# A change to a kernel

A Trainium2 kernel in Tile. Each change is traced through the code before it is run; then its result is given, and at the end why.

## The inputs

From the reference program:

~~~python
D_MODEL = 1024
BATCH = 1
SEQ = 256
DEPTH = 2
N_EVEN = (DEPTH + 1) // 2
N_ODD = DEPTH // 2
A_QK_DIM = 64
A_V_DIM = 2 * A_QK_DIM
A_WIDTH = D_MODEL // 2
A_HEADS = A_WIDTH // A_V_DIM
ROPE_DIM = A_QK_DIM // 4
ROPE_THETA = 500000.0
Q_BLOCK = 128
B_WIDTH = D_MODEL // 2
B_HEADS = 8
B_HEAD_DIM = B_WIDTH // B_HEADS
CONV_WIDTH = 4
LRU_C = 8.0
IN_WIDTH = 3 * A_WIDTH + 2 * B_WIDTH
POOL_WINDOWS = (2, 4, 8, 16)
POOL_GROUPS = len(POOL_WINDOWS)
POOL_GROUP_DIM = D_MODEL // POOL_GROUPS
FFN_DIM = 2816
N_EXPERTS = 8
TOP_K = 2
EXPERT_DIM = 3584
NORM_EPS = 1e-6
SUBLN_EPS = 1e-5
DEPTH_2 = 1
GRID_W = 64
CTX_LEN = 256
CHUNK = 64
F_TINY = 1e-30
DN_HEADS = 4
DN_DK = 128
DN_DV = 128
DN_QK = DN_HEADS * DN_DK
DN_V = DN_HEADS * DN_DV
CONV_K = 3
HG_HEADS = 4
HG_DK = 128
HG_DV = 128
HG_K = HG_HEADS * HG_DK
HG_V = HG_HEADS * HG_DV
N_GROUPS = 4
EXPERTS_PER_GROUP = 8
N_EXPERTS_2 = N_GROUPS * EXPERTS_PER_GROUP
TOP_K_IN_GROUP = 2
D_EXPERT = D_MODEL // 2
MOE_BLOCK = 128
def setup_inputs(seed=0):
    out = dict(first_inputs(seed))
    for name, value in second_inputs(seed + 1).items():
        if name != "x":
            out[name + "_2"] = value
    return out
def setup_inputs(seed=0):
    import zlib
    import numpy as np
    out = dict(_drawn_inputs(seed))
    spreads = {}
    factors = {'rg_ba': 8.0,
     'rg_bx': 8.0,
     'ctx_2': 4.888,
     'c_ctx_2': 8.0,
     'b_ada_2': 3.017,
     'g_mix_2': 8.0,
     'g_ffn_2': 5.401,
     'g_final_2': 7.408,
     'dn_norm_g_2': 8.0,
     'hg_norm_g_2': 8.0,
     'b_router_grp_2': 8.0,
     'b_router_exp_2': 35.772}
    for name, (base, spread) in spreads.items():
        noise = np.random.default_rng([zlib.crc32(name.encode()), seed]).standard_normal(out[name].shape)
        drawn = base * np.exp(spread * noise) if base else spread * noise
        out[name] = jnp.asarray(drawn.astype(out[name].dtype))
    for name, factor in factors.items():
        out[name] = (out[name] * factor).astype(out[name].dtype)
    return out
~~~

## The kernel

This version passes the check below. Parts that the changes do not touch are left out, as marked.

~~~python
import math
from itertools import chain, islice
from contextlib import ExitStack, contextmanager, nullcontext
import numpy as np
import concourse.bass as bass
import concourse.tile as tile
from concourse import mybir
F32 = mybir.dt.float32
F32R = mybir.dt.float32r
BF16 = mybir.dt.bfloat16
I32 = mybir.dt.int32
U32 = mybir.dt.uint32
# ... lines 13 to 16 left out
PSUM = bass.MemoryType.PSUM
# ... lines 18 to 44 left out
def pack_params(I):
    rows = np.zeros((256, 128), np.float32)
    for n, k in COLS:
        rows[COFF[n]:COFF[n] + k] = np.asarray(I[n]).reshape(k, 128)
    brow = np.concatenate([np.asarray(I[n]).reshape(-1) for n, _ in BROWS])
    return {"colrows": rows, "brow": np.ascontiguousarray(brow)}
# ... lines 51 to 79 left out
    slots = np.concatenate([np.arange(64)] + [np.arange(64, 96)] * 4 + [np.arange(64)])[None, :]
# ... lines 81 to 100 left out
    live, due = True, 0.0
# ... lines 102 to 116 left out
def share(main, side, n, cost):
    live, due = True, 0.0
    for _ in main:
        due += n
        while live and due > 0:
            c = cost()
            live = next(side, side) is not side
            due -= 1 + cost() - c
        yield
    if live:
        yield from side
# ... lines 128 to 130 left out
    def tile(self, shape, dt, name=None, tag=None, bufs=None):
        tag, bufs = self.tags.get(name, (tag or name, bufs))
        return self.p.tile(shape, dt, name=name, tag=tag, bufs=bufs)
class Kern:
    def __init__(self, tc, A):
        self.tc, self.nc, self.A = tc, tc.nc, A
        self.ring, self.turn = [], 0
        self.rows = 0
# ... lines 139 to 145 left out
    def pool(self, name, bufs=1, space=None, side=None, tags=None):
        kw = {} if space is None else {"space": space}
        if side:
            kw["side"] = side
        with self.tc.tile_pool(name=name, bufs=bufs, reuse_waits="tile", **kw) as p:
            yield TagPool(p, tags or {})
    def ps(self, tag):
        bufs, = [b for t, b in self.ps_tags if t == tag]
        return self.psp.tile([128, 512], F32, name="ps_" + tag, tag=tag, bufs=bufs)
    def turn_to(self, more=(), without=(), front=()):
        t = self.turn % len(self.ring) if self.ring else 0
        ring = [z for z in self.ring[t:] + self.ring[:t] if z not in without]
        self.ring, self.turn = [*front, *ring, *more], 0
    @contextmanager
    def slots_w(self, name, n):
        with self.pool(name, side="right") as p:
            new = [(p, f"{name}{j}") for j in range(n)]
            self.turn_to(new)
            yield
            self.turn_to(without=new)
    def setup(self):
# ... lines 167 to 174 left out
        rows = c.tile([128, 2, 128], F32, name="rows")
        nc.sync.dma_start(rows, A["colrows"].rearrange("(j p) f -> p j f", p=128))
# ... lines 177 to 192 left out
        with self.pool("ps0", space=PSUM) as pp:
            p = pp.tile([128, 512], F32, name="pcols")
            for j in range(2):
                nc.tensor.transpose(p[:, 128 * j:128 * j + 128], rows[:, j], self.ident)
# ... lines 197 to 248 left out
    def wslot(self):
        pool, tag = self.ring[self.turn % len(self.ring)]
        self.turn += 1
        return pool.tile([128, 2048], F32, name="w", tag=tag)
    def wload(self, src, slot=None):
        w = self.wslot() if slot is None else slot
# ... lines 255 to 271 left out
    def mm(self, out, l, r, start, stop):
        self.rows += int(np.prod(r.shape[1:])) * (4 if r.dtype == F32 else 1)
        return self.nc.tensor.matmul(out, lhsT=l, rhs=r, start=start, stop=stop, skip_group_check=True)
    def proj_tok(self, sp, w, ncol, xh, xl, accs, k0, nk, first, last):
        w = w.rearrange("p k f -> p (k f)")
        per = 1024 // ncol
        for kp in range(0, nk, per):
            m = min(per, nk - kp)
            hi, lo = self.split(sp, w[:, kp * ncol:(kp + m) * ncol], m * ncol)
            for t in range(2):
                s = slice(t * 128, t * 128 + 128)
                for kk in range(m):
                    k = kp + kk
                    a, b = hi[:, kk * ncol:(kk + 1) * ncol], lo[:, kk * ncol:(kk + 1) * ncol]
                    st, en = first and k == 0, last and k == nk - 1
# ... lines 287 to 369 left out
    def mixer(self):
# ... lines 371 to 377 left out
        mp = self.mix
        if True:
# ... lines 380 to 384 left out
            yield from self.to_T(xn, xh, xl, self.col("ln_mix_even", 0, 8), ("mm", "acc"))
# ... lines 386 to 400 left out
            def xgb():
                for j, nm in ((3, "xb"), (4, "gb")):
                    accs = [self.ps("acc"), self.ps("acc")]
                    for c2 in range(2):
                        w = self.wload(wi[:, :, j * 512 + 256 * c2:j * 512 + 256 * c2 + 256])
                        yield from self.proj_T(mp, w, 2, xh, xl, accs[c2:])
                    rec.send((nm, accs))
            def qkv():
                for j, nm in ((0, "q"), (1, "k"), (2, "v")):
                    accs = [self.ps("acc"), self.ps("acc")]
                    for kh in range(2):
                        w = self.wload(wi[:, 4 * kh:4 * kh + 4, j * 512:(j + 1) * 512])
                        yield from self.proj_tok(mp, w, 512, xh, xl, accs, 4 * kh, 4, kh == 0, kh == 1)
# ... lines 414 to 422 left out
            yield from xgb()
            yield from weave(qkv(), rec, 4)
# ... lines 425 to 429 left out
            for f in range(2):
                accs = [self.ps("acc"), self.ps("acc")]
                for k in (4, 0):
                    w = self.wload(wo[:, k:k + 4, f * 512:f * 512 + 512])
                    yield from self.proj_tok(mp, w, 512, ch, cl, accs, k, 4, k == 4, k == 0)
# ... lines 435 to 440 left out
            for t in range(2):
                last = nc.vector.tensor_scalar(self.dg[:, t], self.ident, self.rms(p1, ss, t), None, op0=ALU.mult)
            self.hold = sq, last
# ... lines 444 to 449 left out
    def proj_tok2(self, sp, w, nk, xh, xl, accs, k0, first, last):
        for k in range(nk):
            hi, lo = self.split(sp, w[:, k])
            for t in range(2):
                s = slice(t * 128, t * 128 + 128)
                st, en = first and k == 0, last and k == nk - 1
# ... lines 456 to 579 left out
    def attention(self, mp, ch, cl):
# ... lines 581 to 641 left out
        yield from pipeline([unit(hd) for hd in range(4)], 2)
    def ffn(self):
# ... lines 644 to 648 left out
        wd = A["ffn_wd"].rearrange("b (k p) f -> p (b k) f", p=128)
# ... lines 650 to 656 left out
        F = 2816
        with self.pool("ffn") as fp:
            groups = [(f, min(512, F - f)) for f in range(0, F, 512)]
            pend = None
            def up(f0, n):
# ... lines 662 to 665 left out
                for c2 in range(len(pg)):
                    g = self.wload(wg[:, :, f0 + 256 * c2:f0 + 256 * c2 + 256])
                    yield from self.proj_T(fp, g, 2, xh, xl, pg[c2:])
# ... lines 669 to 673 left out
                for c2 in range(len(pu)):
                    u = self.wload(wu[:, :, f0 + 256 * c2:f0 + 256 * c2 + 256])
                    yield from self.proj_T(fp, u, 2, xh, xl, pu[c2:])
# ... lines 677 to 683 left out
            def down(hh, hl, c0, nch):
                for c in range(0, nch, 2):
                    w = self.wload(wd[:, c0 + c:c0 + c + 2])
                    yield from self.proj_tok2(fp, w, 2, hh, hl, accs, c, c0 + c == 0, c0 + c + 2 == F // 128)
            for gi, (f0, n) in enumerate(groups):
                yield from up(f0, n)
                cur = self._h
                if pend:
                    yield from down(*pend)
                pend = cur
            yield from down(*pend)
        self.residual(accs)
    def poolmix(self):
# ... lines 697 to 700 left out
        with self.pool("pmx") as pp:
# ... lines 702 to 729 left out
            E = self.E1
# ... lines 731 to 872 left out
    def dn_pair(self, pool, ts, kT, qT, beta, g, tag, fine=False):
# ... lines 874 to 879 left out
        for d in range(2):
# ... lines 881 to 897 left out
            E = pool.tile([128, 4, 128], F32, name="dn_E", bufs=2)
# ... lines 899 to 941 left out
        F = pool.tile([128, 8, 128], F32, name="dn_F")
# ... lines 943 to 980 left out
    def dn_step(self, pool, R, d, t, kT, ktok, vtok, beta, s, s_new, o, first, last, tag, fine=False):
# ... lines 982 to 1006 left out
        if o is not None:
            for h in range(4):
                self.mm(hs(o, h), R["at"][:, h], vn[:, h], first and h == 0, last and s is None)
                if s is not None:
                    self.mm(hs(o, h), R["qs"][:, h], s[:, h], False, last)
# ... lines 1012 to 1054 left out
    def context(self, tag="misc"):
# ... lines 1056 to 1059 left out
        with self.pool("cx", tags=self.CX) as cp:
# ... lines 1061 to 1072 left out
            yield from self.to_T_mod(cp, ct, xh, xl, gain, self.modT[:, 0:8, 1], tag)
# ... lines 1074 to 1096 left out
            for n in range(2):
                ts = (n, 1 - n)
                yield from self.dn_pair(cp, ts, kT, None, beta, g, tag, True)
                R = self._pre
                for d in range(2):
                    s = self.dnS[:, d]
                    yield from self.dn_step(cp, R[d], d, ts[d], kT, ktok, vtok, beta, s if n else None, s, None, False,
# ... lines 1104 to 1138 left out
    def x_one(self, pool):
# ... lines 1140 to 1153 left out
        m1, m2 = m[:, 0], m[:, 1]
        nc.vector.tensor_scalar(m1, m1, 1e-6, None, op0=ALU.add)
        nc.vector.scalar_tensor_tensor(m2, m1, 1e-6, m2, op0=ALU.mult, op1=ALU.add)
# ... lines 1157 to 1159 left out
        for t in range(2):
            last = nc.vector.tensor_scalar(dg[:, t], self.ident, r[:, 1, t:t + 1], None, op0=ALU.mult)
        self.hold = sq, last
# ... lines 1163 to 1190 left out
    def mixer2(self, some, more):
# ... lines 1192 to 1196 left out
        with self.pool("hx") as hp:
            x, r, dg = self.x_one(hp)
            yield from self.to_T_mod(hp, [x[:, t] for t in range(2)], xh, xl, gain, self.modT[:, 0:8, 0], "pj", dg)
# ... lines 1200 to 1209 left out
        with self.pool("hg", tags=self.HG) as gp, self.pool("dn", tags=self.DN) as dp:
            yield from self.dn_proj(dp, p2, xh, xl)
            yield from weave(self.dn_chain(dp, odn), self.hg_main(gp, p2, xh, xl, ohg), 1)
            yield from fill
            self.router2(p2)
        more.enter_context(self.slots_w("wq", 3))
        with self.pool("post") as op:
            yield from self.merge(op, p2, xh, xl, odn, ohg, "pj")
# ... lines 1218 to 1247 left out
    def dn_chain(self, dp, odn):
# ... lines 1249 to 1251 left out
        for n in range(2):
            ts = (n, 1 - n)
            yield from self.dn_pair(dp, ts, kT, qT, beta, g, "dn")
            R = self._pre
            for d in range(2):
# ... lines 1257 to 1259 left out
                yield from self.dn_step(dp, R[d], d, t, kT, ktok, vtok, beta, s[d], sn, o, True, True, "dn")
# ... lines 1261 to 1365 left out
    def merge_pre(self, p2, xh, xl):
# ... lines 1367 to 1377 left out
        yield from self.gate_half(p2, xh, xl, self.sg0, 0)
    def merge(self, op, sp, xh, xl, odn, ohg, tag):
# ... lines 1380 to 1397 left out
        yield from self.gate_half(sp, xh, xl, sg1, 1)
# ... lines 1399 to 1404 left out
        for c2 in range(4):
            c = slice(2 * c2, 2 * c2 + 2)
            m, m2 = (fl(mrg[:, j:j + 2]) for j in (c2 % 2 * 4, c2 % 2 * 4 + 2))
            for b, dst in ((0, m), (1, m2)):
# ... lines 1409 to 1412 left out
            nc.vector.tensor_tensor(m, m, m2, op=ALU.add)
# ... lines 1414 to 1420 left out
        for f in range(2):
            accs = [self.ps(("dn", "hg")[f]) for _ in range(2)]
            for kh in range(2):
                w = self.wload(wo[:, 4 * kh:4 * kh + 4, f * 512:f * 512 + 512])
                yield from self.proj_tok(sp, w, 512, mh, ml, accs, 4 * kh, 4, kh == 0, kh == 1)
            fs = slice(f * 512, f * 512 + 512)
            for t in range(2):
                tmp = y2[:, t]
                nc.vector.tensor_tensor(tmp, accs[t], mr[:, fs], op=ALU.mult)
                nc.vector.tensor_tensor(self.h[:, t, fs], self.h[:, t, fs], tmp, op=ALU.add)
                nc.scalar.activation(sg1[:, 2 * t:2 * t + 2].rearrange("p a b -> p (a b)"), self.h[:, t, fs], AF.Square,
                                     accum_out=ss[:, t, f:f + 1])
            for k in range(4 * f, 4 * f + 4, 2):
                p = self.ps("pj")
                for kk in range(2):
                    for t in range(2):
                        nc.tensor.transpose(p[:, kk * 256 + t * 128:kk * 256 + t * 128 + 128],
                                            self.h[:, t, (k + kk) * 128:(k + kk) * 128 + 128], self.ident)
                dst = hT[:, k:k + 2].rearrange("p k t -> p (k t)")
                if k % 4:
                    nc.scalar.copy(dst, p)
                else:
                    nc.vector.tensor_copy(dst, p)
                for kk in range(2):
                    for t in range(2):
                        self.mm(pl[:, t * n:t * n + n], hT[:, k + kk, t * 128:t * 128 + 128], self.rw2[:, k + kk],
                                t == 0 and k + kk == 0, k + kk == 7)
            yield
        s2 = sp.tile([128, 2], F32, name="r2_s2")
        nc.vector.tensor_tensor(s2, ss[:, :, 0], ss[:, :, 1], op=ALU.add)
        r = self.rstd(sp, s2, D, 1e-6, w=2)
        self.rn = self.cst.tile([128, 2], F32, name="m2_r")
        nc.gpsimd.tensor_copy(self.rn, r)
        self.lg = self.cst.tile([128, 2, n], F32, name="m2_lg")
        for t in range(2):
            nc.vector.scalar_tensor_tensor(self.lg[:, t], pl[:, t * n:t * n + n], r[:, t:t + 1], self.cb2, op0=ALU.mult,
                                           op1=ALU.add)
    def router2(self, pool):
        nc, A = self.nc, self.A
        n = 36
        self.gain2 = self.mod_gain(self.col("g_ffn_2", 0, 8), 4, 0, "m2_g")
        bias = self.modT[:, 24:32, 0]
        rw = self.rw2 = pool.tile([128, 8, n], F32, name="rw2")
        for nm, c0, c1 in (("w_router_grp_2", 0, 4), ("w_router_exp_2", 4, 36)):
            nc.gpsimd.dma_start(rw[:, :, c0:c1], A[nm].rearrange("l (k p) e -> p (l k) e", p=128))
        cb = self.cb2 = pool.tile([128, n], F32, name="cb2")
        p = self.ps("hg")
        for k in range(8):
            self.mm(p[:, :n], bias[:, k:k + 1].to_broadcast([128, 128]), rw[:, k], k == 0, k == 7)
        o = BOFF["b_router_grp_2"]
        nc.vector.tensor_tensor(cb, p[:, :n], self.brow[:, o:o + n], op=ALU.add)
        nc.gpsimd.tensor_tensor(rw, rw, self.gain2[:, :, None].to_broadcast([128, 8, n]), op=ALU.mult)
    E1, CAP1, F1 = 8, 96, 3584
    EARLY = 40
    def moe1(self, some, more):
        nc, A = self.nc, self.A
        E, CAP = self.E1, self.CAP1
        mp = self.m1
        comb = mp.tile([128, 2, E], F32, name="comb")
        pos = mp.tile([128, 2, E], F32, name="pos")
        cnt = mp.tile([128, E], I32, name="cnt")
        groups = [(0, 1), (1, 3), (4, 4)]
        tiles = [mp.tile([128, 8, n * CAP], F32, name=f"xg{e}") for e, n in groups]
        xg = [x[:, :, j * CAP:(j + 1) * CAP] for x, (e, n) in zip(tiles, groups) for j in range(n)]
        g8 = self.col("ln_ffn_odd", 0, 8)
        with self.pool("m1e", tags={"yh0": ("msg", 2), "yh1": ("msg", 2)}) as ep:
            slots = ep.tile([128, 256], F32, name="slots")
            nc.gpsimd.dma_start(slots, A["slots"])
            dead = [(mp, "xg1")]
            experts = self.moe1_experts(ep, xg, comb, pos, cnt, slots, dead)
            with self.pool("m1r") as rp:
                yield from self.route1(rp, tiles, groups, comb, pos, cnt, islice(experts, self.EARLY))
            more.close()
# ... lines 1494 to 1500 stand in the diff
    def route1(self, rp, tiles, groups, comb, pos, cnt, experts):
        nc, A = self.nc, self.A
        E, CAP = self.E1, self.CAP1
        g8 = self.col("ln_ffn_odd", 0, 8)
        h, r = self.h, self.rn
        xnh = rp.tile([128, 2, D], F32R, name="m1xh")
        xnl = rp.tile([128, 2, D], F32R, name="m1xl")
        for t in range(2):
            nc.scalar.activation(xnh[:, t], h[:, t], AF.Copy, scale=r[:, t:t + 1])
        def rest(t, s):
            return nc.vector.scalar_tensor_tensor(xnl[:, t, s], h[:, t, s], r[:, t:t + 1], xnh[:, t, s].bitcast(F32),
                                                  op0=ALU.mult, op1=ALU.subtract)
        def pick(i, late=lambda: 0):
            e, n = groups[i]
            Sm = rp.tile([128, 2, 4 * CAP], F32R, name="m1S", bufs=1)[:, :, :n * CAP]
            self.picks(Sm, pos, e, n, CAP)
            late()
            yield from self.gather(xnh, xnl, Sm, 0, n * CAP, tiles[i], g8, None)
        def late():
            for f in range(2):
                self.after(rest(1, slice(f * 512, f * 512 + 512)), self.last_dve)
        rest(0, slice(0, D))
        ohs, sel = self.top2(rp, self.lg, E)
        self.slots(rp, sel, pos, cnt, E)
        first = pick(0, late)
        for _ in range(3):
            next(first)
        mx = self._mx
        gt = rp.tile([128, 2, 2], F32, name="m1gt")
        d = rp.tile([128, 2], F32, name="m1d")
        nc.vector.tensor_tensor(d, mx[:, :, 1], mx[:, :, 0], op=ALU.subtract)
        nc.scalar.activation(d, d, AF.Exp)
        nc.vector.tensor_scalar(gt[:, :, 0], d, 1.0, None, op0=ALU.add)
        nc.vector.reciprocal(gt[:, :, 0], gt[:, :, 0])
        nc.vector.tensor_tensor(gt[:, :, 1], gt[:, :, 0], d, op=ALU.mult)
        self.gates(rp, ohs, gt, comb, E)
        for z, x in zip(self.xn_dram, (xnh, xnl)):
            nc.gpsimd.dma_start(z, x.bitcast(F32))
        yield from weave(islice(experts, 5), first, 1)
        yield from weave(experts, chain(pick(1), pick(2)), 0.5)
    def moe1_experts(self, mp, xg, comb, pos, cnt, slots, dead):
        nc, A = self.nc, self.A
        CAP = self.CAP1
        wg, wu, wd = A["moe_wg"], A["moe_wu"], A["moe_wd"]
        for e in range(self.E1):
            if e == 4:
                self.turn_to(dead)
            x = xg[e]
            held = nc.tensor.value_load(cnt[0:1, e:e + 1], min_val=0, max_val=256)
            sd = mp.tile([128, 2, 256], F32, name="sd", bufs=1)
            sT = mp.tile([128, 2, 256], F32R, name="sT", bufs=1)
            for tc in range(2):
                nc.vector.tensor_scalar(sd[:, tc], slots, pos[:, tc, e:e + 1], None, op0=ALU.is_equal)
            hT = [mp.tile([128, 7, 128], F32, name=f"hT{t}", bufs=1) for t in range(3)]
            for ab, (c0, w) in enumerate(((0, 512), (2048, 384))):
                pg = [[self.ps("gu") for _ in range(2)] for _ in range(3)]
                for m in range(2):
                    nc.vector.memset(pg[2][m][:, :w], 0.0)
                for k in range(8):
                    wt = [self.wload(z[0, e, k * 128:k * 128 + 128, c0:c0 + 4 * w]) for z in (wg, wu)]
                    for m in range(2):
                        for c in range(4):
                            a = self.mm(pg[c // 2][m][64 * (c % 2):64 * (c % 2) + 64, :w], x[:, k, 0:64],
                                        wt[m][:, c * w:c * w + w], k == 0, k == 7)
                    with self.tc.If(held > 64):
                        for m in range(2):
                            for c in range(4):
                                b = self.mm(pg[2][m][32 * c:32 * c + 32, :w], x[:, k, 64:96],
                                            wt[m][:, c * w:c * w + w], False, False)
                                if m == c == 0:
                                    self.after(b, a)
# ... lines 1572 to 1594 left out
            for j in range(7):
                c0, w, jj = (0, 512, j) if j < 4 else (2048, 384, j - 4)
                src = wd[0, e, c0:c0 + 4 * w].rearrange("(c f) d -> f c d", c=4)[jj * 128:jj * 128 + 128]
# ... lines 1598 to 1623 left out
                    self.mm(p, l, yh[half], True, False)
                    self.mm(p, l, yl[half], False, True)
                    dst = self.h[:, tc, half * 512:half * 512 + 512]
                    nc.vector.scalar_tensor_tensor(dst, p, comb[:, tc, e:e + 1], dst, op0=ALU.mult, op1=ALU.add)
            yield
    E2, CAP2, F2 = 32, 64, 512
    def moe2(self):
        nc, A = self.nc, self.A
        E, CAP = self.E2, self.CAP2
        mp = self.m2
        comb = mp.tile([128, 2, E], F32, name="comb2")
        pos = mp.tile([128, 2, E], F32, name="pos2")
        cnt = mp.tile([128, E], I32, name="cnt2")
        xnh = mp.tile([128, 2, D], F32R, name="m2xh")
        xnl = mp.tile([128, 2, D], F32R, name="m2xl")
        facc = mp.tile([128, 2, D], F32, name="facc")
        gain = self.gain2
        bias = self.modT[:, 24:32, 0]
        self.turn_to(front=[(self.st, "states"), *((self.p2x, z) for z in ("s_z", "x2h", "x2l", "sgate0"))])
        with self.pool("m2r") as rp:
            h, r, lg = self.h, self.rn, self.lg
            for t in range(2):
                nc.scalar.activation(xnh[:, t], h[:, t], AF.Copy, scale=r[:, t:t + 1])
            def rest(t, s):
                return nc.vector.scalar_tensor_tensor(xnl[:, t, s], h[:, t, s], r[:, t:t + 1], xnh[:, t, s].bitcast(F32),
                                                      op0=ALU.mult, op1=ALU.subtract)
            rest(0, slice(0, D))
            gl = rp.tile([128, 2, 8], F32, name="m2gl")
            nc.vector.memset(gl, NEG)
            nc.vector.tensor_copy(gl[:, :, 0:4], lg[:, :, 0:4])
            gm = rp.tile([128, 2, 8], F32, name="m2gm")
            gi = rp.tile([128, 2, 8], U32, name="m2gi")
            for t in range(2):
                nc.vector.max(gm[:, t], gl[:, t])
                nc.vector.max_index(gi[:, t], gm[:, t], gl[:, t])
            gif = rp.tile([128, 2, 1], F32, name="m2gf")
            nc.vector.tensor_copy(gif, gi[:, :, 0:1])
            pen = rp.tile([128, 2, 4], F32, name="m2pen")
            nc.vector.tensor_tensor(pen, self.K["iota"][:, None, :4].to_broadcast([128, 2, 4]),
                                    gif.to_broadcast([128, 2, 4]), op=ALU.is_equal)
            nc.vector.tensor_scalar(pen, pen, -1.0, -NEG, op0=ALU.add, op1=ALU.mult)
            dx = rp.tile([128, 2, 4], F32, name="m2dx")
            nc.vector.tensor_tensor(dx, lg[:, :, 0:4], gm[:, :, 0:1].to_broadcast([128, 2, 4]), op=ALU.subtract)
            nc.scalar.activation(dx, dx, AF.Exp)
            gp = rp.tile([128, 2], F32, name="m2gp")
            nc.vector.tensor_reduce(gp, dx, axis=AX.X, op=ALU.add)
            nc.vector.reciprocal(gp, gp)
            le = rp.tile([128, 2, E], F32, name="m2le")
            for t in range(2):
                nc.vector.tensor_tensor(le[:, t].rearrange("p (g e) -> p g e", g=4),
                                        lg[:, t, 4:36].rearrange("p (g e) -> p g e", g=4),
                                        pen[:, t, :, None].to_broadcast([128, 4, 8]), op=ALU.add)
            ohs, sel = self.top2(rp, le, E)
            self.slots(rp, sel, pos, cnt, E)
            S0 = mp.tile([128, 2, 2 * CAP], F32R, name="m2S0")
            self.picks(S0, pos, 0, 2, CAP)
            for f in range(2):
                self.after(rest(1, slice(f * 512, f * 512 + 512)), self.last_dve)
            mx = self._mx
            gt = rp.tile([128, 2, 2], F32, name="m2gt")
            d = rp.tile([128, 2], F32, name="m2d")
            nc.vector.tensor_tensor(d, mx[:, :, 1], mx[:, :, 0], op=ALU.subtract)
            nc.scalar.activation(d, d, AF.Exp)
            nc.vector.tensor_scalar(gt[:, :, 0], d, 1.0, None, op0=ALU.add)
            nc.vector.reciprocal(gt[:, :, 0], gt[:, :, 0])
            nc.vector.tensor_tensor(gt[:, :, 0], gt[:, :, 0], gp, op=ALU.mult)
            nc.vector.tensor_tensor(gt[:, :, 1], gt[:, :, 0], d, op=ALU.mult)
            self.gates(rp, ohs, gt, comb, E)
            yield
        nc.gpsimd.memset(facc, 0.0)
        with self.pool("m2e") as ep:
            yield from self.moe2_experts(ep, S0, xnh, xnl, gain, bias, comb, pos, cnt, facc)
# ... lines 1696 to 1702 stand in the diff
            pg = self.ps("gu")
            for m, w in enumerate((wg, wu)):
                for k in range(8):
                    next(feed, None)
                    for c in range(2):
                        self.mm(pg[64 * c:64 * c + 64, m * 256:m * 256 + 256], x[:, k],
                                w[k // 4][:, k % 4, c * 256:c * 256 + 256], m == 0 and k == 0, k == 7)
                yield
            sg = mp.tile([128, 256], F32, name="sg2", bufs=2)
            nc.scalar.activation(sg, pg[:, :256], AF.Silu)
            nc.vector.tensor_tensor(sg, pg[:, 256:512], sg, op=ALU.mult)
            return sg
        def second(e, sg):
            z = A["w_exp_down_2"][0, e].rearrange("(j p) d -> p j d", p=128)
            late = e >= E - 2
            if e < E - 1:
                wd = [w[:, j] for w in halves(z, 2) for j in range(2)]
            else:
                w = self.wload(z[:, 0:2])
                wd = [w[:, 0], w[:, 1], *(self.wload(z[:, j:j + 1])[:, 0] for j in (2, 3))]
            p = self.ps("misc")
            for b in range(2):
                nc.tensor.transpose(p[:, b * 128:b * 128 + 128], sg[:, b * 128:b * 128 + 128], self.ident)
            hT = mp.tile([128, 2, 128], F32, name="hT2", bufs=2)
            nc.scalar.copy(hT.rearrange("p b f -> p (b f)"), p[:, :256])
            sd = mp.tile([128, 2, 2, CAP], F32, name="sd2", bufs=2)
            for tc in range(2):
                io = self.K["iota"][:, None, :CAP].to_broadcast([128, 2, CAP])
                if late:
                    nc.vector.tensor_scalar(sd[:, tc], io, pos[:, tc, e:e + 1], comb[:, tc, e:e + 1], op0=ALU.is_equal,
                                            op1=ALU.mult)
                else:
                    nc.vector.tensor_scalar(sd[:, tc], io, pos[:, tc, e:e + 1], None, op0=ALU.is_equal)
            p = self.ps("misc")
            for tc in range(2):
                nc.tensor.transpose(p[:, tc * 128:tc * 128 + 128], sd[:, tc].rearrange("p a s -> p (a s)"), self.ident)
            sT = mp.tile([128, 256], F32 if late else F32R, name="sT2", bufs=2)
            nc.scalar.copy(sT, p[:, :256])
            yield
            py = self.ps("py")
            for j in range(4):
                c, b = divmod(j, 2)
                for half in range(2):
                    self.mm(py[64 * half:64 * half + 64], hT[:, b, 64 * c:64 * c + 64],
                            wd[j][:, half * 512:half * 512 + 512], j == 0, j == 3)
            if late:
                y = mp.tile([128, 512], F32, name="yh2", bufs=2)
                nc.vector.tensor_tensor(y, py, m5h, op=ALU.mult)
                yield
                for tc in range(2):
                    for half in range(2):
                        r = slice(64 * half, 64 * half + 64)
                        self.mm(accs[tc][half], sT[r, tc * 128:tc * 128 + 128], y[r], e == E - 2, e == E - 1)
                        if e == E - 1:
                            s = slice(half * 512, half * 512 + 512)
                            dst = self.h[:, tc, s]
                            nc.vector.tensor_tensor(dst, accs[tc][half], dst, op=ALU.add)
                            nc.scalar.activation(facc[:, tc, s], dst, AF.Square, accum_out=ss[:, tc, half:half + 1])
                    if e == E - 1:
                        finish(tc)
                yield True
                return
            yh = mp.tile([128, 512], F32R, name="yh2", bufs=2)
            yl = mp.tile([128, 512], F32R, name="yl2", bufs=2)
            nc.scalar.copy(yh, py)
            nc.vector.tensor_tensor(yl, py, yh.bitcast(F32), op=ALU.subtract)
            yield
            for tc in range(2):
                for half in range(2):
                    p = self.ps("misc")
                    r = slice(64 * half, 64 * half + 64)
                    l = sT[r, tc * 128:tc * 128 + 128]
                    self.mm(p, l, yh[r], True, False)
                    self.mm(p, l, yl[r], False, True)
                    s = slice(half * 512, half * 512 + 512)
                    dst = facc[:, tc, s]
                    nc.vector.scalar_tensor_tensor(dst, p, comb[:, tc, e:e + 1], dst, op0=ALU.mult, op1=ALU.add)
            yield True
        out = A["out"].rearrange("b (t p) d -> p (b t) d", p=128)
        def finish(t):
            s1 = mp.tile([128, 1], F32, name="f_s1", bufs=2)
            nc.vector.tensor_tensor(s1, ss[:, t, 0:1], ss[:, t, 1:2], op=ALU.add)
            r = self.rstd(mp, s1, D, 1e-6)
            for half in range(2):
                s = slice(half * 512, half * 512 + 512)
                nc.vector.scalar_tensor_tensor(self.h[:, t, s], self.h[:, t, s], r, gf[:, s], op0=ALU.mult, op1=ALU.mult)
                (nc.sync if half else nc.scalar).dma_start(out[:, t, s], self.h[:, t, s])
        live = []
        def pipe(e, x, feed=iter(())):
            f = first(e, x, feed) if e < E else iter(())
            while True:
                try:
                    next(f)
                except StopIteration as r:
                    if r.value is not None:
                        live.append(second(e, r.value))
                        return
                    if not live:
                        return
                for g in live[::-1]:
                    if next(g, 0):
                        live.remove(g)
                if e == E - 1 and len(live) == 1 and not done:
                    turnover()
                yield
        done = []
        def turnover():
            done.append(1)
            self.overflow("ov2", cnt, E, CAP, self.F2, A["w_exp_gate_2"], A["w_exp_up_2"], A["w_exp_down_2"], comb, pos,
                          gain, bias, facc)
            for t in range(2):
                nc.vector.tensor_tensor(facc[:, t], facc[:, t], m5, op=ALU.mult)
                nc.vector.tensor_tensor(self.h[:, t], self.h[:, t], facc[:, t], op=ALU.add)
        for e in range(E):
            if e in groups:
# ... lines 1818 to 1833 stand in the diff
                m5h = mp.tile([128, 512], F32, name="m5h")
                for half in range(2):
                    r = slice(64 * half, 64 * half + 64)
                    nc.scalar.copy(m5h[r], m5[r, half * 512:half * 512 + 512])
                ss = mp.tile([128, 2, 2], F32, name="f_ss", bufs=1)
        next(live[1])
        next(live[1])
        yield
        accs = [[self.ps("misc") for half in range(2)] for tc in range(2)]
        next(live[0])
        yield from live[1]
    def overflow(self, tag, cnt, E, cap, F, wg, wu, wd, comb, pos, gain, bias, dst):
        nc, tc = self.nc, self.tc
        with self.pool(tag) as op:
            m = op.tile([128, 1], I32, name=tag + "mx")
            nc.vector.tensor_reduce(m, cnt, axis=AX.X, op=ALU.max)
            r = nc.values_load(m[0:1, 0:1], min_val=0, max_val=S)
            wov = op.tile([128, 2, E], F32, name=tag + "wv")
            gu, dh = self.wslot(), self.wslot()
            xn = gu.rearrange("p (t d) -> p t d", t=2)
            xT = self.wslot().rearrange("p (k t) -> p k t", k=8)
            gt, ut = (gu[:, 1024 * j:1024 * j + 1024].rearrange("p (k f) -> p k f", k=8) for j in range(2))
            dt, hh = dh[:, :D], dh[:, D:D + 256]
            with tc.If(r > cap):
                nc.vector.scalar_tensor_tensor(wov, pos, float(cap), comb, op0=ALU.is_ge, op1=ALU.mult)
                if dst is not self.h:
                    for t in range(2):
                        nc.vector.tensor_scalar(xn[:, t], self.h[:, t], self.rn[:, t:t + 1], None, op0=ALU.mult)
                else:
                    nc.gpsimd.dma_start(xn, self.xn_dram[0])
                    lo = xT.rearrange("p k t -> p (k t)").rearrange("p (t d) -> p t d", t=2)
                    nc.gpsimd.dma_start(lo, self.xn_dram[1])
                    nc.vector.tensor_tensor(xn, xn, lo, op=ALU.add)
                for k in range(8):
                    p = self.ps("misc")
                    for t in range(2):
                        nc.tensor.transpose(p[:, t * 128:t * 128 + 128], xn[:, t, k * 128:k * 128 + 128], self.ident)
                    if bias is None:
                        nc.vector.tensor_scalar(xT[:, k], p[:, :256], gain[:, k:k + 1], None, op0=ALU.mult)
                    else:
                        nc.vector.tensor_scalar(xT[:, k], p[:, :256], gain[:, k:k + 1], bias[:, k:k + 1],
                                                op0=ALU.mult, op1=ALU.add)
                with tc.For_i(0, E, 1) as e:
                    with tc.For_i(0, F, 128) as f:
                        for z, w in ((gt, wg), (ut, wu)):
                            src = w[:, bass.ds(e, 1), :, bass.ds(f, 128)].rearrange("b e (k p) f -> p (b e k) f", p=128)
                            nc.gpsimd.dma_start(z, src)
                        nc.gpsimd.dma_start(dt, wd[:, bass.ds(e, 1), bass.ds(f, 128), :].rearrange("b e p d -> p (b e d)"))
                        p = self.ps("misc")
                        for m_, z in enumerate((gt, ut)):
                            for k in range(8):
                                self.mm(p[:, m_ * 256:m_ * 256 + 256], z[:, k], xT[:, k], m_ == 0 and k == 0, k == 7)
                        nc.scalar.activation(hh, p[:, :256], AF.Silu)
                        nc.vector.tensor_tensor(hh, p[:, 256:512], hh, op=ALU.mult)
                        for t in range(2):
                            for half in range(2):
                                q = self.ps("misc")
                                self.mm(q, hh[:, t * 128:t * 128 + 128], dt[:, half * 512:half * 512 + 512], True, True)
                                d = dst[:, t, half * 512:half * 512 + 512]
                                nc.vector.scalar_tensor_tensor(d, q, wov[:, t, bass.ds(e, 1)], d, op0=ALU.mult, op1=ALU.add)
    def top2(self, rp, lg, n):
        nc = self.nc
        mx = rp.tile([128, 2, 8], F32, name="t2mx")
        ix = rp.tile([128, 2, 8], U32, name="t2ix")
        ixf = rp.tile([128, 2, 2], F32, name="t2if")
        for t in range(2):
            nc.vector.max(mx[:, t], lg[:, t])
            nc.vector.max_index(ix[:, t], mx[:, t], lg[:, t])
        nc.vector.tensor_copy(ixf, ix[:, :, 0:2])
        oh = []
        for j in range(2):
            o = rp.tile([128, 2, n], F32, name=f"t2oh{j}")
# ... lines 1906 to 1921 left out
        st, on = self.bf[:, 3], self.bf[:, 4]
        self.mm(pr[:, 0:n], st, sel[:, 0], True, True)
        self.mm(pr[:, n:2 * n], on, sel[:, 0], False, False)
        self.mm(pr[:, n:2 * n], st, sel[:, 1], False, True)
        self.mm(pr[:, 2 * n:3 * n], on, sel[:, 0], False, False)
        self.mm(pr[:, 2 * n:3 * n], on, sel[:, 1], False, True)
        for t in range(2):
            nc.vector.scalar_tensor_tensor(pos[:, t], pr[:, t * n:t * n + n], 1.0, sel[:, t], op0=ALU.add, op1=ALU.mult)
        self.last_dve = nc.vector.tensor_scalar(pos, pos, -1.0, None, op0=ALU.add)
        nc.vector.tensor_copy(cnt, pr[:, 2 * n:3 * n])
    def picks(self, Sm, pos, e, n, cap):
        io = self.K["iota"][:, None, :cap].to_broadcast([128, n, cap])
        for t in range(2):
            self.last_dve = self.nc.vector.tensor_tensor(
                Sm[:, t].rearrange("p (e s) -> p e s", e=n), io, pos[:, t, e:e + n, None].to_broadcast([128, n, cap]),
                op=ALU.is_equal)
    def gather(self, xnh, xnl, Sm, c0, n, xg, gain, bias):
        nc = self.nc
        for k in range(8):
            p = self.ps("misc")
            s = slice(k * 128, k * 128 + 128)
            for t in range(2):
                self.mm(p[:, :n], xnh[:, t, s], Sm[:, t, c0:c0 + n], t == 0, False)
                self.mm(p[:, :n], xnl[:, t, s], Sm[:, t, c0:c0 + n], False, t == 1)
            g = gain[:, k:k + 1]
            if bias is None:
                if k % 2:
                    nc.scalar.activation(xg[:, k], p[:, :n], AF.Copy, scale=g)
                else:
                    nc.vector.tensor_scalar(xg[:, k], p[:, :n], g, None, op0=ALU.mult)
            else:
                b = bias[:, k:k + 1]
                if k % 2:
                    nc.scalar.activation(xg[:, k], p[:, :n], AF.Identity, scale=g, bias=b)
                else:
                    nc.vector.tensor_scalar(xg[:, k], p[:, :n], g, b, op0=ALU.mult, op1=ALU.add)
            yield
def pipeline(gens, depth):
    gens = list(gens)
    live = []
    while gens or live:
        if gens and len(live) < depth:
            live.append(gens.pop(0))
        for g in list(live):
            try:
                next(g)
            except StopIteration:
                live.remove(g)
        yield
def body(tc, A):
    k = Kern(tc, A)
    with k.es, tc.tile_pool(name="dr", bufs=1, space=bass.MemoryType.DRAM) as dr, k.slots_w("w", 4):
        k.setup()
        k.xn_dram = [dr.tile([128, 2, D], F32, name=f"xnd{j}") for j in range(2)]
        k.nsplit = 2
        some, more = ExitStack(), ExitStack()
        some.enter_context(k.slots_w("wa", 3))
        with k.pool("p1") as k.p1, k.pool("p1b") as k.p1b, k.pool("psa", space=PSUM) as psa:
            k.psa = psa.tile([128, 512], F32, name="ps_ada")
            with k.pool("psp0", space=PSUM) as k.psp, k.pool("mix") as k.mix:
                k.ps_tags = [("acc", 3), ("mm", 4)]
                run(k.mixer())
            more.enter_context(k.slots_w("wx", 5))
            with k.pool("psp1", space=PSUM) as k.psp, k.pool("p1c") as k.p1c:
                k.ps_tags = [("acc", 4), ("mm", 3)]
                run(k.to_T(k.h, k.xh, k.xl, k.col("ln_ffn_even", 0, 8), scale=k.dg))
                run(weave(k.ffn(), k.ada_rest, 0.15))
                more.enter_context(k.slots_w("wz", 1))
                run(k.poolmix())
        with k.pool("st") as k.st:
            with k.pool("psp2", space=PSUM) as k.psp, k.pool("m1") as k.m1:
                k.ps_tags = [("gu", 6), ("misc", 2)]
                run(k.moe1(some, more))
            with k.pool("p2x") as k.p2x:
# ... lines 1996 to 2002 stand in the diff
        "router_w", "moe_wg", "moe_wu", "moe_wd", "final_g", "ctx_2", "w_ada_2", "b_ada_2", "g_final_2", "w_in_2",
        "w_br_dn_2", "w_br_hg_2", "w_out_2", "w_router_grp_2", "w_router_exp_2", "w_exp_gate_2", "w_exp_up_2",
        "w_exp_down_2"]
def kernel(**inputs):
    import concourse.bacc as bacc
    from concourse.bass_utils import run_bass_kernel_spmd
    arrays = {n: np.ascontiguousarray(inputs[n]) for n in USED}
    arrays.update(pack_params(inputs))
    c0, c1, cx = shape_consts()
    for j, c in enumerate((c0, c1)):
        arrays[f"consts{j}"] = np.ascontiguousarray(np.concatenate(list(c.values()), 1), dtype=np.float32)
    arrays.update(cx)
    arrays["bands"] = pool_bands()
    nc = bacc.Bacc("TRN2", target_bir_lowering=False, num_devices=1)
    A = {n: nc.dram_tensor("in_" + n, a.shape, mybir.dt.from_np(a.dtype), kind="ExternalInput").ap()
         for n, a in arrays.items()}
    A["const_layout"] = [[(n, v.shape[1]) for n, v in c.items()] for c in (c0, c1)]
    A["out"] = nc.dram_tensor("out_0", (1, S, D), F32, kind="ExternalOutput").ap()
    with tile.TileContext(nc) as tc:
        body(tc, A)
    r = run_bass_kernel_spmd(nc, [{"in_" + n: a for n, a in arrays.items()}], core_ids=[0])
    return r.results[0]["out_0"]
~~~

## The check

Each version is built for the chip and then run in the instruction-level simulator with its race detector on. The run must end, and the outputs must be finite and agree with the reference within bounds. A version can fail by a data race, a semaphore race, a deadlock, NaN or inf, wrong values, a read of memory that it has not written, or a refusal by the build. The simulator fills memory that was never written with NaN and refuses most reads of bytes that still belong to an earlier tile. Tile gives a tile its slot at its first write; tiles of one tag take their slots in the order in which the code first writes them, while other ready work may be reordered; a deadlock over slots is found when the kernel is built.

## Change 1, to the kernel above

~~~diff
--- before.py
+++ after.py
@@ -1494,7 +1494,7 @@
             some.enter_context(self.slots_w("wb", 1))
             self.spill = lambda: self.overflow(
                 "ov1", cnt, E, CAP, self.F1, A["moe_wg"], A["moe_wu"], A["moe_wd"], comb, pos, g8, None, self.h)
-            yield from share(experts, self.context(), 1.2, lambda: self.rows / 2400)
+            yield from share(experts, self.context(), 1.22, lambda: self.rows / 2400)
             self.turn_to(without=dead)
             self.fg = self.wslot()[:, :D]
             nc.sync.dma_start(self.fg, A["final_g"].partition_broadcast(128))
@@ -1696,7 +1696,7 @@
     def moe2_experts(self, mp, S0, xnh, xnl, gain, bias, comb, pos, cnt, facc):
         nc, A = self.nc, self.A
         E, CAP = self.E2, self.CAP2
-        groups = {0: 2, 2: 2, **{e: 4 for e in range(4, E, 4)}}
+        groups = {e: 2 for e in range(0, E, 2)}
         halves = lambda z, n: [self.wload(z[:, n * i:n * i + n]) for i in range(2)]
         def first(e, x, feed):
             wg, wu = (halves(A[z][0, e].rearrange("(k p) f -> p k f", p=128), 4) for z in ("w_exp_gate_2", "w_exp_up_2"))
@@ -1818,16 +1818,16 @@
                 e0, n = e, groups[e]
                 Sm = S0
                 if e:
-                    Sm = mp.tile([128, 2, 4 * CAP], F32R, name="m2S", bufs=1)[:, :, :n * CAP]
+                    Sm = mp.tile([128, 2, 2 * CAP], F32R, name="m2S", bufs=1)[:, :, :n * CAP]
                     self.picks(Sm, pos, e, n, CAP)
-                xg = mp.tile([128, 8, 4 * CAP], F32, name="m2xg", bufs=2)[:, :, :n * CAP]
+                xg = mp.tile([128, 8, 2 * CAP], F32, name="m2xg", bufs=2)[:, :, :n * CAP]
                 feed = self.gather(xnh, xnl, Sm, 0, n * CAP, xg, gain, bias)
                 for _ in range(3 if e == 0 else 8):
                     next(feed)
                 yield
             yield from pipe(e, xg[:, :, (e - e0) * CAP:(e - e0 + 1) * CAP], feed)
             if e == E - 4:
-                last = mp.tile([128, 8, 4 * CAP], F32, name="m2xg", bufs=2).rearrange("p k (a c) -> p (k a c)", a=1)
+                last = self.wslot()
                 m5, gf = last[:, :D], last[:, D:]
                 nc.gpsimd.dma_start(gf, A["g_final_2"].partition_broadcast(128))
                 self.mod_row(5, m5, "misc")
@@ -1996,7 +1996,7 @@
                 with k.pool("psp3", space=PSUM) as k.psp, k.pool("p2") as k.p2:
                     k.ps_tags = [("pj", 3), ("dn", 3), ("hg", 2)]
                     run(k.mixer2(some, more))
-                with more, k.slots_w("wd", 3), k.pool("psp4", space=PSUM) as k.psp, k.pool("m2") as k.m2:
+                with more, k.slots_w("wd", 4), k.pool("psp4", space=PSUM) as k.psp, k.pool("m2") as k.m2:
                     k.ps_tags = [("gu", 2), ("py", 2), ("misc", 4)]
                     run(k.moe2())
 USED = ["x", "w_in_even", "rg_wa", "rg_wx", "w_out_even", "ffn_wg", "ffn_wu", "ffn_wd", "pool_w", "pool_scale",
~~~

### Trace

1. Hunks, in order.
   - `share(...)` factor goes 1.2 to 1.22: interleave of experts and `context()` only.
   - `groups` becomes 2 experts at every even e, so 16 groups: tags `m2S`, `m2xg`.
   - `m2S` goes to [128,2,128] and `m2xg` to [128,8,128], bufs=2.
   - `last` leaves tag `m2xg` for `self.wslot()`, a ring slot holding `m5` and `gf`.
   - `wd` goes from 3 slots to 4.

2. Share factor. `due += n` per main step, `due -= 1 + cost() - c` per side step. Only the emission order of two generators moves slightly. Side left over is drained by `yield from side`. The intermixed bodies are partly left out, so their slot order cannot be replayed, but no buffer or shape changes.

3. Group shapes. At e=0, `Sm = S0` has 2*64 = 128 columns, n=2, and `gather` writes `xg[:, k]` of 128 columns. At e=2, 16 and 30, `Sm[:, :, :128]` fills the full `m2S`, and `picks(Sm, pos, e, 2, CAP)` reads pos for e and e+1, at most 31. The slice `(e - e0) * CAP` gives 0:64 or 64:128, inside the tile. For e>0 eight `next(feed)` calls run all eight k, so x is whole before `first`. For e=0 three run first, and `next(feed, None)` precedes each matmul k, writing k=3 at the first matmul. Every read follows its write.

4. Does `m2xg` with bufs=2 block? Group 4 needs group 0's slot, read by experts 0 and 1, both already emitted by `first`; `second` never reads x. Group 30 takes group 26's slot, read by experts 26 and 27. It is free in time.

5. Space. `m2xg` was 2*8192 B = 16384 and is 8192; `m2S` was 2048 and is 1024. Freed: 9216 B. Added: one `wd` slot of 2048*4 = 8192 B. Net 1024 B less in the moe2 region.

6. `last = self.wslot()` is [128,2048] F32, so `last[:, :D]` and `last[:, D:]` are 1024 wide each and fit. `gf` is written by the gpsimd DMA and `m5` by `mod_row` before `m5h` reads `m5`. Shapes and initialisation are sound.

7. Who else takes that slot? `wslot` does `self.ring[self.turn % len(self.ring)]` and increments. Nothing removes the chosen entry: no `turn_to(without=...)` follows in the printed lines from there to the end of `moe2_experts`. So after R further calls (R = ring length) the same pool and tag return. Is `last` finished by then? `m5` is read in `turnover` and `gf` in `finish(t)`, called from `second(31)`.

8. Calls after `last`, allocated once `pipe(28)` has returned. By then `first(28)` and `second(27)` have loaded. `pipe(29)`: `first(29)` 4, `second(28)` 2, total 6. `pipe(30)`: 4 + 2, total 12. `pipe(31)`: 4 + 2, total 18. `turnover` calls `overflow`: `gu, dh` and `xT`, total 21. `second(31)`: `self.wload(z[:, 0:2])` plus two, total 24. All 24 come before `finish` is emitted.

9. Ring length. Printed members: front 5 (`states`, `s_z`, `x2h`, `x2l`, `sgate0`), `w` 4, `wq` 3, `wd` 4, so 16. Some of `mixer2` is left out, so `wa` 3 and `wb` 1 might remain: 20. A bound from space: the Trainium skill's SBUF page leaves about 208 KiB per partition. `h`, `xnh`, `xnl`, `facc` take 32 KiB and `m2xg` 8 KiB, leaving 168 KiB, at most 21 slots of 8 KiB. R is therefore below 24 in any case.

10. With R=16 the 16th call lies in `pipe(31)`, among loads of expert 31 and the down weights of 30. Its first write needs the slot of `last`. That slot is released only after `finish` reads `gf`. `finish` needs `ss`, from `h`, from `accs` matmuls of experts 30 and 31, which need those very weights. With R=20 or 21 the call falls in `overflow`, whose conditional must pass before `turnover`'s update of `h`, again ahead of `finish`. Each gives a cycle: load waits on release, release on `finish`, `finish` on load.

11. Did the old code escape this? Its `last` took an `m2xg` slot; the groups ended at e=28, so nothing asked for that slot later. The change moves a long-lived tile into a rotating ring.

12. Weighing: steps 3 to 6 show no bounds, initialisation or space failure. The slot cycle holds on every schedule, since the tag has one slot and its first writes keep code order. The build should stop on a deadlock over the slot of `last`; the main uncertainty is ring handling in unprinted lines.

Verdict before the run: it deadlocks (chance of passing: 6 in 100).

### Result

The version deadlocked.

~~~text
DeadlockException: Deadlock detected!
Tile w_17825 (needed by I-17826, InstDMACopy from kernel.py::259) is waiting for a slot of tag 'wd0' of pool 'wd' (bufs=1); all of that tag's slots are held by w_17575.
If the tiles on a line above must be live at the same time, raise bufs= for their tag or give some of them another tag.
  line 2021, in kernel: with tile.TileContext(nc) as tc:
~~~

## Trying a fix

Steps 7 to 10 found this fault. The holder `w_17575` of `wd0` (bufs=1) fits `last`, and `w_17825` the later ring load. The repair must keep `last` on its slot while removing that slot from later turns; a separate tile would cost 8192 B.

~~~diff
--- before.py
+++ after.py
@@ -1829,4 +1829,5 @@
             if e == E - 4:
                 last = self.wslot()
+                self.turn_to(without=[self.ring[(self.turn - 1) % len(self.ring)]])
                 m5, gf = last[:, :D], last[:, D:]
                 nc.gpsimd.dma_start(gf, A["g_final_2"].partition_broadcast(128))
~~~

`wslot` has already advanced `turn`, so the entry at `turn - 1` is the one `last` took. `turn_to` drops it and keeps the order of the rest, so no later load waits on `finish`. No space is added. After that point the ring is one shorter, as long as it was before `wd` grew. The remaining risk is a second fault hidden by the deadlock, in the smaller groups or the 1.22 interleave; neither looks likely. Chance of passing: 88 in 100.

The patched version passed the check.

The run confirms that taking the entry of `last` out of the ring ends the deadlock, and that nothing fatal was hidden behind it; the patched version was not run on a chip. The patch cures the fault for the check. It gives up one ring slot for the loads after `last`, so the added `wd` slot brings those no longer ring. No run tested the 1.22 factor or the smaller groups alone.

## Why change 1 failed

The rule, from the settled facts on Tile, is that a tile gets its slot at its first write, tiles of one tag are first written in code order, and the slot must have been released. Before the change `last` came from `m2xg`, whose final group began at e=28, so nothing asked for that slot again.

On a chip. The build stops while the instructions are being ordered, so no program exists and nothing reaches a chip.

The trace in hindsight. The forecast was right, and steps 7 to 10 decided it. The counts 6, 12, 18, 21 and 24 hold, as do the 9216 B freed against 8192 B added. Step 9 left the ring length between the 16 printed entries and 21, and step 12 left ring handling in unprinted lines open. The message settles that a ring slot came round while held. It names an `InstDMACopy`, which fits a weight load, and the slot `wd0` narrows the ring length. In `moe2_experts`, 172 `wslot` calls come before `last`, and `wd0` stands fourth from the end of the ring. If `last` is the holder, 176 must be a multiple of the length, and of 16 to 21 only 16 fits. With 16 entries, and if `mod_row` takes no slot, the 16th call is the last of the four loads of `first(31)`. Whether `mod_row` takes ring slots stays unseen. The patched version passed once the entry of `last` left the ring, which bears out step 7.

To carry over. When a long-lived tile is moved into a rotating ring of one-buffer slots, count the later `wslot` calls up to its last reader against the ring length, and check whether its entry is taken out of the ring.
